# A change to a kernel

A Trainium2 kernel in Tile for eight cores. Each change is traced through the code before it is run; then its result is given, and at the end why.

## The inputs

From the reference program:

~~~python
D_MODEL = 1024
BATCH = 1
SEQ = 1024
DEPTH = 2
N_MIXERS = 2
N_A_LAYERS = (DEPTH + 1) // 2
N_B_LAYERS = DEPTH // 2
CHUNK = 128
GATE_WIDTH = D_MODEL
GATE_GROUPS = 8
GATE_GROUP_DIM = GATE_WIDTH // GATE_GROUPS
WINDOW_DILATIONS = ((128, 1), (512, 4), (2048, 16))
N_DIL_GROUPS = len(WINDOW_DILATIONS)
ATT_HEADS = 8
HEAD_DIM = 64
ATT_WIDTH = ATT_HEADS * HEAD_DIM
N_BUCKETS = 32
MAX_EXACT = N_BUCKETS // 2
REL_MAX_DISTANCE = max(w for w, _ in WINDOW_DILATIONS)
D_FF = 4 * D_MODEL
EPS = 1e-6
NEG_INF = -1e30
kernel_name = "interleaved_gmlp_dilated_attention_trunk"
_drawn_inputs = setup_float32
def setup_float32(seed: int = 0) -> dict:
    key = jax.random.key(0)
    ks = jax.random.split(key, 16)
    f32 = jnp.float32
    nrm = lambda k, shape, s: jax.random.normal(k, shape, f32) * s
    qkv_cols = 3 * N_DIL_GROUPS * ATT_HEADS * HEAD_DIM
    return {
        "x": jax.random.normal(ks[0], (BATCH, SEQ, D_MODEL), f32),
        "mix_norm_g": 1.0 + nrm(ks[1], (DEPTH, D_MODEL), 0.05),
        "mlp_norm_g": 1.0 + nrm(ks[2], (DEPTH, D_MODEL), 0.05),
        "final_norm_g": 1.0 + nrm(ks[3], (D_MODEL,), 0.05),
        "a_w_in": nrm(ks[4], (N_A_LAYERS, D_MODEL, 2 * GATE_WIDTH), D_MODEL ** -0.5),
        "a_ln_g": 1.0 + nrm(ks[5], (N_A_LAYERS, GATE_WIDTH), 0.05),
        "a_ln_b": nrm(ks[6], (N_A_LAYERS, GATE_WIDTH), 0.02),
        "a_w_s": nrm(ks[7], (N_A_LAYERS, GATE_GROUPS, CHUNK, CHUNK), CHUNK ** -0.5),
        "a_b_s": 1.0 + nrm(ks[8], (N_A_LAYERS, GATE_GROUPS, CHUNK), 0.1),
        "a_w_out": nrm(ks[9], (N_A_LAYERS, GATE_WIDTH, D_MODEL), GATE_WIDTH ** -0.5),
        "b_w_qkv": nrm(ks[10], (N_B_LAYERS, D_MODEL, qkv_cols), D_MODEL ** -0.5),
        "b_w_out": nrm(ks[11], (N_B_LAYERS, ATT_WIDTH, D_MODEL), ATT_WIDTH ** -0.5),
        "rel_bias": nrm(ks[12], (N_BUCKETS, N_DIL_GROUPS * ATT_HEADS), 0.5),
        "w_up": nrm(ks[13], (DEPTH, D_MODEL, D_FF), D_MODEL ** -0.5),
        "w_down": nrm(ks[14], (DEPTH, D_FF, D_MODEL), D_FF ** -0.5),
    }
def setup_float32(seed=0):
    import zlib
    import numpy as np
    out = dict(_drawn_inputs(seed))
    spreads = {}
    factors = {'a_ln_g': 2.7, 'a_ln_b': 6.621}
    for name, (base, spread) in spreads.items():
        noise = np.random.default_rng([zlib.crc32(name.encode()), seed]).standard_normal(out[name].shape)
        drawn = base * np.exp(spread * noise) if base else spread * noise
        out[name] = __import__('jax').numpy.asarray(drawn.astype(out[name].dtype))
    for name, factor in factors.items():
        out[name] = (out[name] * factor).astype(out[name].dtype)
    return out
def setup_inputs():
    return {k: jnp.asarray(v).astype(jnp.bfloat16) for k, v in setup_float32(0).items()}
~~~

## The kernel

This version passes the check below. Parts that the changes do not touch are left out, as marked.

~~~python
import contextlib
import math
import ml_dtypes
import numpy as np
from concourse import bass, mybir
from concourse.libnrt import PhysicalAddress
from concourse.kernels.custom_comms.operand import DstId, remote_transfer
BF = mybir.dt.bfloat16
F32 = mybir.dt.float32
I32 = mybir.dt.int32
ACTF = mybir.ActivationFunctionType
ALU = mybir.AluOpType
AX = mybir.AxisListType
POOL = mybir.EngineType.Pool
GROUP = [list(range(8))]
D = 1024
EPS = 1e-6
NEG = -1e30
L0 = L1 = L2 = 383
def input_shard_spec():
    pair = ("core_a", "core_b")
    return {
        "x": (None, pair, None),
        "a_ln_g": (None, "hbm"),
        "a_ln_b": (None, "hbm"),
        "a_w_s": (None, "hbm", None, None),
        "a_b_s": (None, "hbm", None),
        "a_w_out": (None, "hbm", None),
        "w_up": (None, None, "hbm"),
        "w_down": (None, "hbm", None),
    }
def _bucket(dist):
    dist = np.asarray(dist)
    nf = np.maximum(dist, 1).astype(np.float32)
    large = 16 + (np.log(nf / 16) / math.log(2048 / 16) * 16).astype(np.int32)
    return np.where(dist < 16, dist, np.minimum(large, 31))
def _consts():
# ... lines 38 to 49 left out
    def put(col, dist):
        hot[int(_bucket(np.array([dist]))[0]), col] = 1.0
        neg[0, col] = 0.0
# ... lines 53 to 55 left out
    for i in range(L1):
        d = 255 - i
        if 0 <= d <= 128:
            put(L0 + i, 4 * d)
        if d >= 0 and d % 4 == 0:
            put(L0 + L1 + i, 4 * d)
    b = ml_dtypes.bfloat16
    return c.reshape(128, 512).astype(b), hot.astype(b), neg.astype(b)
def kernel(tc, ins, outs):
    nc = tc.nc
    PE, DVE, ACT, SP, GP = nc.tensor, nc.vector, nc.scalar, nc.sync, nc.gpsimd
# ... lines 67 to 72 left out
    def dep(later, earlier):
        tc.add_manual_dep(
            later.ins,
            earlier.ins.name,
            mybir.DependencyInfo(mybir.DependencyClass.Sync, mybir.DependencyReason.DATA),
            reason="queue order",
        )
    def after(later, earlier):
        tc.add_manual_dep(
            later.ins,
            earlier.ins.name,
            mybir.DependencyInfo(mybir.DependencyClass.NoSync, mybir.DependencyReason.DATA),
            reason="engine order",
        )
    with contextlib.ExitStack() as st:
        cp = st.enter_context(tc.sbuf_pool(name="cp", bufs=1))
        wp = st.enter_context(tc.sbuf_pool(name="wp", bufs=20))
        dp = st.enter_context(tc.tile_pool(name="dp", bufs=1, space=bass.MemoryType.DRAM))
        ps = st.enter_context(tc.psum_pool(name="ps", bufs=4))
        pst = contextlib.ExitStack()
        pb_ = [pst.enter_context(tc.psum_pool(name="pac0", bufs=4))]
        cur = [cp]
        def sb(shape, dt, name, tag=None, bufs=None):
            return cur[0].tile(shape, dt, name=name, tag=tag or name, bufs=bufs)
        def keep(shape, dt, name, tag=None, bufs=None):
            return cp.tile(shape, dt, name=name, tag=tag or name, bufs=bufs)
        def mm(shape=(128, 512), dt=F32):
            return ps.tile(list(shape), dt, name="mm", tag="mm", bufs=4)
        def acc():
            return pb_[0].tile([128, 1024], F32, name="acc", tag="acc", bufs=2)
        def acs():
            return [pb_[0].tile([128, 512], F32, name="ac", tag="ac", bufs=4) for _ in range(2)]
        def tr(shape):
            return mm(shape, BF)
        ones = keep([128, 128], BF, "ones")
        DVE.memset(ones[:], 1.0)
        epsc = keep([128, 1], F32, "epsc")
        DVE.memset(epsc[:], EPS)
        zt = keep([128, 512], BF, "zt")
        DVE.memset(zt[:], 0.0)
        def fill(n):
            for _ in range(n):
                PE.matmul(mm()[:], zt[:, 0:128], zt[:], start=True, stop=True)
        warm = keep([128, 1], F32, "warm")
        ACT.activation(warm[:], epsc[:], ACTF.Sqrt)
        fill(10)
        q0p = keep([128, 8, 128], BF, "q0p")
        k0p = keep([128, 8, 128], BF, "k0p")
        qx = [[keep([128, 8, 128], BF, f"q{g}{ab}") for ab in "ab"] for g in (1, 2)]
# ... lines 122 to 130 left out
        ident, permA, permB, tril = (cpk[:, i, :] for i in range(4))
# ... lines 132 to 140 left out
        def piece(out, in_, depth=3):
            d = SP.dma_start(out=out, in_=in_)
            stream.append(d)
            if depth and len(stream) > depth:
                dep(d, stream[-1 - depth])
            return d
        def chunk(t, src, depth=3):
            n = t.shape[1] // 2
            a = piece(t[:, 0:n], src[:, 0:n], depth)
            piece(t[:, n : 2 * n], src[:, n : 2 * n], depth)
            return a
        wuv = ins["a_w_in"][0].rearrange("(kt p) f -> p kt f", p=128)
        wv = [wp.tile([128, 4, 512], BF, name="w", tag="w") for _ in range(2)]
        wu = [wp.tile([128, 4, 512], BF, name="w", tag="w") for _ in range(2)]
        for i in range(2):
            SP.dma_start(out=wv[i][:], in_=wuv[:, 4 * i : 4 * i + 4, bass.ds(par * 512 + 1024, 512)])
        for i in range(2):
            SP.dma_start(out=wu[i][:], in_=wuv[:, 4 * i : 4 * i + 4, bass.ds(par * 512, 512)])
        def bcast(t, row, n, eng):
            eng.dma_start(out=t[:], in_=bass.AP(row.tensor, row.offset, [[0, 128], [1, n]]))
        wsn = sb([128, 4, 128], BF, "wsn")
# ... lines 162 to 172 left out
        wo = [wp.tile([128, 2, 1024], BF, name="w", tag="w") for _ in range(2)]
        for i in range(2):
            chunk(wo[i], wo_d[:, 2 * i : 2 * i + 2, :])
        def load_up(layer):
            up_d = ins["w_up"][layer].rearrange("(kt p) f -> p kt f", p=128)
            up = [wp.tile([128, 8, 256], BF, name="w", tag="w") for _ in range(8)]
            first = None
            for c in range(8):
                a = chunk(up[c], up_d[:, :, 256 * c : 256 * c + 256])
                first = first or a
            return up, first
        def load_dn(layer):
            dn_d = ins["w_down"][layer].rearrange("(m p) n -> p m n", p=128)
            dn = [wp.tile([128, 2, 1024], BF, name="w", tag="w") for _ in range(8)]
            first = None
            for c in range(8):
                a = chunk(dn[c], dn_d[:, 2 * c : 2 * c + 2, :])
                first = first or a
            return dn, first
# ... lines 192 to 201 left out
        def small(n=1, name="sm"):
            uid[0] += 1
            return keep([128, n], F32, f"{name}{uid[0]}")
        def sumsq(src, p0, p1, out):
            n = src.shape[-1]
            ACT.activation(junk[p0:p1, 0:n], src, ACTF.Square, scale=1.0 / 32.0, accum_out=out)
        def rstd_act(ms, p0, p1):
            r = small()
            ACT.activation(r[p0:p1], ms, ACTF.Sqrt, bias=epsc[p0:p1])
            DVE.reciprocal(r[p0:p1], r[p0:p1])
            return r
        def rstd_dve(cols):
            n = len(cols)
            a, x, t = small(n), small(n), small(n)
            for i, m in enumerate(cols):
                DVE.tensor_scalar(a[:, i : i + 1], m, EPS, 256.0, ALU.add, ALU.mult)
            for i in range(n):
                DVE.tensor_scalar(x[:, i : i + 1].bitcast(I32), a[:, i : i + 1].bitcast(I32), -0.5, 0x5F3759DF, ALU.mult, ALU.add)
            for c in (3.0, 12.0):
                for i in range(n):
                    X, T = x[:, i : i + 1], t[:, i : i + 1]
                    DVE.scalar_tensor_tensor(T, X, a[:, i : i + 1], X, ALU.mult, ALU.mult)
                for i in range(n):
                    X, T = x[:, i : i + 1], t[:, i : i + 1]
                    DVE.scalar_tensor_tensor(X, T, c, X, ALU.subtract, ALU.mult)
            return x
        def pair_move(cc, sem, moves):
            for arm in tc.SwitchCoreId([POOL], n=128):
                pd = PhysicalAddress.from_phys(int(arm) ^ 1)
# ... lines 231 to 244 left out
        def pair_send(moves):
            dsts = [d for _, d in moves]
            with tc.collective(replica_groups=GROUP, shared_outs=dsts, sems=1, alternate_barrier_sems=True) as cc:
                pair_move(cc, cc.sems[0], moves)
                return cc.wait_inc(cc.sems[0], 16, acquire=dsts)
        def pair_send2(moves):
            dsts = [d for _, d in moves]
            with tc.collective(replica_groups=GROUP, shared_outs=dsts, sems=len(moves), alternate_barrier_sems=True) as cc:
                for i, m in enumerate(moves):
                    pair_move(cc, cc.sems[i], [m])
                for i, d in enumerate(dsts):
                    cc.wait_inc(cc.sems[i], 16, acquire=[d])
        def chip_send(dst, src, **kw):
            with tc.collective(replica_groups=GROUP, shared_outs=[dst], sems=1, alternate_barrier_sems=True) as cc:
                inc = cc.remote_dma_broadcast_einops(dst, src, remote_sem=cc.sems[0], **kw)
                return cc.wait_inc(cc.sems[0], inc, acquire=[dst])
        gT = keep([128, 32], F32, "gT")
        t = tr([128, 32])
        PE.transpose(t[:], gn[:], ident[0:32, 0:32])
        DVE.tensor_copy(gT[:], t[:])
        def gcol(which, half=None):
            c0 = 8 * which + (4 * half if half is not None else 0)
            n = 4 if half is not None else 8
            return gT[:, c0 : c0 + n].unsqueeze(2).broadcast_to([128, n, 128])
        def to_feat(src, which, half, dst):
            t = tr([128, 4, 128])
            for k in range(4):
                kt = 4 * half + k
                PE.transpose(t[:, k, :], src[:, 128 * kt : 128 * kt + 128], ident)
            return DVE.tensor_tensor(dst, t[:], gcol(which, half), ALU.mult)
# ... lines 275 to 283 left out
        pv = [mm(), mm()]
        def vproj(s, kts):
            for kt in kts:
                PE.matmul(pv[s][:], yta[:, s, kt, :], wv[kt // 4][:, kt % 4, :], start=kt == 0, stop=kt == 7)
# ... lines 288 to 324 left out
        def hs(nh):
            return slice(512 * nh, 512 * nh + 512)
# ... lines 327 to 330 left out
        for nh in range(2):
# ... lines 332 to 358 left out
        for nh in range(2):
# ... lines 360 to 363 left out
        for nh in range(2):
            for ct in range(4):
                PE.matmul(aown[nh][:], pt[0][:, ct, :], wo[ct // 2][:, ct % 2, hs(nh)], start=False, stop=ct == 3)
        def enter_mlp(a, base, layer):
            hT = [keep([128, 8, 128], BF, f"hT{o}_{layer}", f"hT{o}", 1) for o in range(2)]
            for nh in range(2):
                DVE.tensor_tensor(h16[:, hs(nh)], a[nh][:], base[nh], ALU.add)
                last = to_feat(h16, 2 + layer, nh, hT[0][:, 4 * nh : 4 * nh + 4])
            got = pair_send([(hT[0][:], hT[1][:])])
            if layer == 0:
                dep(fdn0, got)
            ss = small(2)
            for nh in range(2):
                after(DVE.tensor_tensor(h[:, hs(nh)], a[nh][:], base[nh], ALU.add), last)
                sumsq(h[:, hs(nh)], 0, 128, ss[:, nh : nh + 1])
            r2 = small()
            DVE.scalar_tensor_tensor(r2[:], ss[:, 0:1], EPS, ss[:, 1:2], ALU.add, ALU.add)
            DVE.reciprocal(r2[:], r2[:])
            if layer == 0:
                ACT.activation(warm[:], r2[:], ACTF.Exp, scale=0.0)
            return hT, r2
        def relu2(dst, p):
            rl = keep([128, 512], BF, "rl", "rl", 2)
            ACT.activation(rl[:], p, ACTF.Relu)
            DVE.tensor_tensor(dst, rl[:].rearrange("p (a b) -> p a b", b=dst.shape[-1]), rl[:].rearrange("p (a b) -> p a b", b=dst.shape[-1]), ALU.mult)
        hT, r2 = enter_mlp(aown, [q[:] for q in recv], 0)
        stA.close()
        cur[0] = st.enter_context(tc.sbuf_pool(name="pb", bufs=1))
        wq = sb([128, 8, 9, 64], BF, "wq")
        wq_d = ins["b_w_qkv"][0].rearrange("(kt p) (c h e) -> p kt c h e", p=128, c=9, h=8)
        for i, c in enumerate((0, 1, 3, 4, 2, 5, 6, 7, 8)):
            piece(wq[:, :, i, :], wq_d[:, :, c, bass.ds(pid, 1), :].rearrange("p k h e -> p k (h e)"))
        gfin = keep([128, D], BF, "gfin")
        bcast(gfin, ins["final_norm_g"][:], D, SP)
        bo = [wp.tile([128, 2, 1024], BF, name="w", tag="w") for _ in range(2)]
        bo_d = ins["b_w_out"][0].rearrange("(ct p) n -> p ct n", p=128)
        for i in range(2):
            chunk(bo[i], bo_d[:, 2 * i : 2 * i + 2, :])
        def bias_tables():
            LT = L0 + L1 + L2
            vec = sb([1, LT], BF, "vec")
            for i in range(3):
                o = L0 * i
                p = mm([1, 512])
                PE.matmul(p[:, 0:L0], rel[:, i : i + 1], hots[:, o : o + L0], start=True, stop=True)
                DVE.tensor_tensor(vec[:, o : o + L0], p[:, 0:L0], negs[:, o : o + L0], ALU.add)
            vecd = dp.tile([1, LT], BF, name="vecd")
            ACT.dma_start(out=vecd[:], in_=vec[:])
            bt0 = sb([128, 256], BF, "bt0")
            vd = vecd[:]
            ACT.dma_start(out=bt0[:], in_=bass.AP(vd.tensor, vd.offset, [[1, 128], [1, 256]]))
            bt12 = sb([128, 2, 352], BF, "bt12")
            for r4 in range(4):
                ACT.dma_start(out=bt12[32 * r4 : 32 * r4 + 32], in_=bass.AP(vd.tensor, vd.offset + L0, [[1, 32], [L1, 2], [1, 352]]))
            return bt0, bt12
        h1 = [keep([128, 16, 128], BF, f"h1_{o}_0", f"h1_{o}", 1) for o in range(2)]
        for o in range(2):
            if o == 1:
                bt0, bt12 = bias_tables()
            for m4 in range(4):
                p = mm([128, 4, 128])
                for mi in range(4):
                    m = 4 * m4 + mi
                    for kt in range(8):
                        PE.matmul(p[:, mi, :], up0[m // 2][:, kt, 128 * (m % 2) : 128 * (m % 2) + 128], hT[o][:, kt, :], start=kt == 0, stop=kt == 7)
                relu2(h1[o][:, 4 * m4 : 4 * m4 + 4, :], p[:].rearrange("p a b -> p (a b)"))
        def down(a, src, dn, nh, ms=range(16), cs=None):
            for m in ms:
                PE.matmul(a[:, 0 : (cs.stop - cs.start) if cs else 512], src[:, m, :], dn[m // 2][:, m % 2, cs or hs(nh)], start=m == 0, stop=m == 15)
# ... lines 433 to 438 left out
        for nh in range(2):
# ... lines 440 to 442 left out
        for nh in range(2):
            DVE.scalar_tensor_tensor(h[:, hs(nh)], rcv[nh][:], r2[:], h[:, hs(nh)], ALU.mult, ALU.add)
        aw = [pb_[0].tile([128, 512], F32, name="ac", tag="ac", bufs=4) for _ in range(4)]
        settle = []
        def leave0(q):
            cs = slice(256 * q, 256 * q + 256)
            DVE.scalar_tensor_tensor(h16[:, cs], aw[q][:, 0:256], r2[:], h[:, cs], ALU.mult, ALU.add)
            t = tr([128, 2, 128])
            for k in range(2):
                kt = 2 * q + k
                PE.transpose(t[:, k, :], h16[:, 128 * kt : 128 * kt + 128], ident)
            last = DVE.tensor_tensor(ysd[q][:], t[:], gT[:, 8 + 2 * q : 10 + 2 * q].unsqueeze(2).broadcast_to([128, 2, 128]), ALU.mult)
            incs.append(cc.remote_dma_broadcast_einops(evs[q], ysd[q][:].rearrange("p k t -> p (k t)"), remote_sem=cc.sems[q], repeat="R p f -> S p R f"))
            if q:
                cc.wait_inc(cc.sems[q - 1], incs[q - 1], acquire=[evs[q - 1]])
            after(DVE.scalar_tensor_tensor(h[:, cs], aw[q][:, 0:256], r2[:], h[:, cs], ALU.mult, ALU.add), last)
            sumsq(h[:, cs], 0, 128, sp2[:, q : q + 1])
        rrow = sb([2, 128], BF, "rrow")
        rall = sb([2, 8, 128], BF, "rall")
        evs = [ev[:, q].rearrange("p r k t -> p r (k t)") for q in range(4)]
        incs = []
        agx = contextlib.ExitStack()
        cc = agx.enter_context(tc.collective(replica_groups=GROUP, shared_outs=evs + [rall[:]], sems=5, alternate_barrier_sems=True))
        for q in range(4):
            cs = slice(256 * q, 256 * q + 256)
            down(aw[q], h1[0], dn0, None, range(0, 8), cs)
            if q:
                leave0(q - 1)
            down(aw[q], h1[0], dn0, None, range(8, 16), cs)
        leave0(3)
        ss = small()
        DVE.tensor_reduce(ss[:], sp2[:], AX.X, ALU.add)
        r = rstd_dve([ss[:]])
        rl2 = sb([128, 2], BF, "rl2")
        DVE.tensor_copy(rl2[:, 0:1], r[:])
        DVE.tensor_tensor(rl2[:, 1:2], r[:], rl2[:, 0:1], ALU.subtract)
        p = mm([2, 128])
        rowm = PE.matmul(p[:], rl2[:], ident, start=True, stop=True)
        ACT.copy(rrow[:], p[:])
        incs.append(cc.remote_dma_broadcast_einops(rall[:], rrow[:], remote_sem=cc.sems[4], repeat="R p f -> S p R f"))
        cc.wait_inc(cc.sems[3], incs[3], acquire=[evs[3]])
        cc.wait_inc(cc.sems[4], incs[4], acquire=[rall[:]])
        agx.close()
        pst.close()
        pb_[0] = pst.enter_context(tc.psum_pool(name="pac1", bufs=2))
        qka = [acc(), acc()]
        qa = [t_[:, 0:512] for t_ in qka]
        ka = [t_[:, 512:1024] for t_ in qka]
        qk2 = [mm(), mm()]
        def toks(kt, b0, b1):
            return ev[:, kt // 2, b0:b1, kt % 2, :]
        def proj(out, w0, nh, kts):
            first = None
            for kt in kts:
                m = PE.matmul(out, wq[:, kt, w0 : w0 + 2, :], toks(kt, 4 * nh, 4 * nh + 4), start=kt == 0, stop=kt == 7)
                first = first or m
            return first
        def proj3(nh, kts):
            first = proj(qa[nh], 0, nh, kts)
            proj(ka[nh], 2, nh, kts)
            proj(qk2[nh][:], 4, nh, kts)
            return first
        for q in range(2):
            for nh in range(2):
                first = proj3(nh, range(2 * q, 2 * q + 2))
        after(rowm, first)
        proj3(0, range(4, 8))
        Rb = sb([128, 8, 128], F32, "Rb")
        rtok = sb([128, 8], F32, "rtok")
        for nh in range(2):
            p = mm([128, 4, 128])
            rm = PE.matmul(p[:], ones[0:2], rall[:, 4 * nh : 4 * nh + 4, :], start=True, stop=True)
            rcp = ACT.copy(Rb[:, 4 * nh : 4 * nh + 4], p[:])
        after(proj3(1, range(4, 8)), rm)
        p = mm([128, 8])
        for b in range(8):
            PE.matmul(p[:, b : b + 1], rall[:, b, :], ones[0:2, 0:1], start=True, stop=True)
        ACT.copy(rtok[:], p[:])
        kx = [sb([128, 2, 8, 32], BF, f"k{g}") for g in (1, 2)]
        def v4(ap):
            return ap.rearrange("p (b r k) -> p b r k", b=4, r=4)
        def evac_q(src, p0, nh, g):
            bs = slice(4 * nh, 4 * nh + 4)
            for r4 in range(4):
                o0 = 64 * (r4 % 2)
                DVE.scalar_tensor_tensor(
                    qx[g][r4 // 2][o0 : o0 + 64, bs, 32 * r4 : 32 * r4 + 32],
                    v4(src)[:, :, r4, :],
                    0.125,
                    Rb[p0 : p0 + 64, bs, 32 * r4 : 32 * r4 + 32],
                    ALU.mult,
                    ALU.mult,
                )
        def evac_k(src, nh, g):
            bs = slice(4 * nh, 4 * nh + 4)
            rv = Rb[64:128, bs, :].rearrange("p b (ab r k) -> p r ab b k", ab=2, r=2)
            sv = src.rearrange("p (b ab r k) -> p r ab b k", b=4, ab=2, r=2)
            for r2_ in range(2):
                DVE.tensor_tensor(kx[g][64 * r2_ : 64 * r2_ + 64, :, bs, :], sv[:, r2_], rv[:, r2_], ALU.mult)
        v0 = sb([128, 8, 64], BF, "v0")
        v12 = sb([128, 4, 2, 2, 64], BF, "v12")
        def evac_qk(nh):
            bs = slice(4 * nh, 4 * nh + 4)
            DVE.scalar_tensor_tensor(q0p[0:64, bs, :], qa[nh][0:64].rearrange("p (b t) -> p b t", b=4), 0.125, Rb[0:64, bs, :], ALU.mult, ALU.mult)
            evac_q(qa[nh][64:128], 64, nh, 0)
            DVE.tensor_tensor(k0p[0:64, bs, :], ka[nh][0:64].rearrange("p (b t) -> p b t", b=4), Rb[0:64, bs, :], ALU.mult)
            evac_k(ka[nh][64:128], nh, 0)
            evac_q(qk2[nh][0:64], 0, nh, 1)
            evac_k(qk2[nh][64:128], nh, 1)
        def values(nh):
            bs = slice(4 * nh, 4 * nh + 4)
            p = mm([128, 4, 128])
            for kt in range(8):
                PE.matmul(p[:], wq[:, kt, 7:9, :], toks(kt, 4 * nh, 4 * nh + 4), start=kt == 0, stop=kt == 7)
            vt = sb([128, 4, 4, 32], BF, "vt", "vt", 2)
            DVE.tensor_tensor(vt[:].rearrange("p r c k -> p c r k"), p[:].rearrange("p c (r k) -> p c r k", r=4), Rb[:, bs, :].rearrange("p c (r k) -> p c r k", r=4), ALU.mult)
            p = mm([128, 4, 64])
            for b in range(4):
                for kt in range(8):
                    PE.matmul(p[:, b, :], toks(kt, 4 * nh + b, 4 * nh + b + 1).rearrange("p b t -> p (b t)"), wq[:, kt, 6, :], start=kt == 0, stop=kt == 7)
            t = tr([128, 4, 128])
            for r4 in range(4):
                PE.transpose(t[:, r4, :], vt[:, r4].rearrange("p c k -> p (c k)"), ident)
            ACT.copy(v12[:, :, nh].rearrange("p r g d -> p r (g d)"), t[:])
            DVE.tensor_tensor(v0[:, bs], p[:], rtok[:, bs].unsqueeze(2).broadcast_to([128, 4, 64]), ALU.mult)
        osb = sb([128, 8, 64], BF, "osb")
        def block(b):
            n = b + 1
            w0 = 256 if b else 128
            nb = 4 if n <= 4 else 8
            nk = 32 * nb
            s0, s1 = 256 - w0, 256 + 2 * nk
            sp = acc()
            j0 = 256 - 32 * n
            g0, g1, g2 = sp[:, s0:256], sp[:, 256 : 256 + nk], sp[:, 256 + nk : s1]
            b0 = bt0[:, 256 - w0 : 256].rearrange("p (b kk r) -> p b r kk", kk=32, r=4)
            PE.matmul(g0, permA, b0, start=True, stop=False)
            if nk == 128:
                PE.matmul(sp[:, 256:s1], permB, bt12[:, :, j0 : j0 + nk], start=False, stop=False)
            else:
                PE.matmul(g1, permB, bt12[:, 0, j0 : j0 + nk], start=False, stop=False)
                PE.matmul(g2, permB, bt12[:, 1, j0 : j0 + nk], start=True, stop=False)
            kb = b - 1 if b else 0
            PE.matmul(g0, q0p[:, b, :], k0p[:, kb : b + 1, :], start=False, stop=False)
            last1 = nk == 128
            for gi, go in enumerate((g1, g2)):
                for ab in range(2):
                    PE.matmul(go, qx[gi][ab][:, b, :], kx[gi][:, ab, 0:nb, :], start=False, stop=ab == 1 and (gi == 1 or nk == 256))
            nm = sb([128, 1], F32, "nm", "nm", 3)
            DVE.tensor_reduce(nm[:], sp[:, s0:s1], AX.X, ALU.max, negate=True)
            pr = sb([128, 768], BF, "pr", "pr", 3)
            den = sb([128, 1], F32, "den", "den", 3)
            wid = s1 - s0
            ACT.activation(pr[:, 0:wid], sp[:, s0:s1], ACTF.Exp, bias=nm[:], accum_out=den[:])
            rden = sb([128, 1], F32, "rden", "rden", 3)
            DVE.reciprocal(rden[:], den[:])
            nt = wid // 128
            t = tr([128, nt, 128])
            for i in range(nt):
                PE.transpose(t[:, i, :], pr[:, 128 * i : 128 * i + 128], ident)
            ptt = sb([128, 6, 128], BF, "ptt", "ptt", 3)
            nv = nt // 2
            DVE.tensor_copy(ptt[:, 0:nv], t[:, 0:nv])
            ACT.copy(ptt[:, nv:nt], t[:, nv:nt])
            op = mm([128, 4, 64])
            tiles = [v0[:, j, :].unsqueeze(1).broadcast_to([128, 4, 64]) for j in range(kb, b + 1)]
            tiles += [v12[:, :, m, g, :] for g in range(2) for m in range(nb // 4)]
            for i, rhs in enumerate(tiles):
                PE.matmul(op[:], ptt[:, i, :], rhs, start=i == 0, stop=i == nt - 1)
            for r4 in range(4):
                rs = slice(32 * r4, 32 * r4 + 32)
                if r4 % 2:
                    ACT.mul(osb[rs, b, :], op[rs, r4, :], rden[rs])
                else:
                    DVE.tensor_scalar(osb[rs, b, :], op[rs, r4, :], rden[rs], None, ALU.mult)
            return rden
        evac_qk(0)
        values(0)
        block(1)
        evac_qk(1)
        block(2)
        block(3)
        values(1)
        for b in (4, 5, 6, 7):
            block(b)
        rden = block(0)
        ACT.activation(warm[:], rden[:], ACTF.Sqrt)
        fill(10)
        oall = sb([128, 8, 64], BF, "oall")
        a2a = chip_send(oall[:], osb[:], rearrange="R p S f -> S p R f")
        t = tr([128, 4, 128])
        for ct in range(4):
            PE.transpose(t[:, ct, :], oall[:, 2 * ct : 2 * ct + 2, :].rearrange("p a b -> p (a b)"), ident)
        ot = sb([128, 4, 128], BF, "ot")
        DVE.tensor_copy(ot[:], t[:])
        pst.close()
        pb_[0] = st.enter_context(tc.psum_pool(name="pac2", bufs=4))
        a = acs()
        for nh in range(2):
            for ct in range(4):
                PE.matmul(a[nh][:], ot[:, ct, :], bo[ct // 2][:, ct % 2, hs(nh)], start=ct == 0, stop=ct == 3)
        up1, f1 = load_up(1)
        dn1, f2 = load_dn(1)
        dep(f1, rcp)
        hT, r2 = enter_mlp(a, [h[:, hs(nh)] for nh in range(2)], 1)
        h1 = [keep([128, 16, 128], BF, f"h1_{e}_1", f"h1_{e}", 1) for e in range(2)]
        fin = sb([128, 2, 8, 512], BF, "fin", "ev", 1)
        ov = outs[0][0].rearrange("(R kk r) (c d) -> r c kk R d", kk=32, r=4, c=2)
        for e in range(2):
            cs = slice(64 * e, 64 * e + 64)
            for o in (0, 1):
                c0 = 64 * o if e == 0 else 64 * (1 - o)
                for m8 in range(2):
                    p = mm([128, 8, 64])
                    for mi in range(8):
                        m = 8 * m8 + mi
                        for kt in range(8):
                            PE.matmul(p[:, mi, :], up1[m // 2][:, kt, 128 * (m % 2) : 128 * (m % 2) + 128], hT[o][:, kt, cs], start=kt == 0, stop=kt == 7)
                    relu2(h1[e][:, 8 * m8 : 8 * m8 + 8, c0 : c0 + 64], p[:].rearrange("p a b -> p (a b)"))
            (p0, p1), (o0, o1) = ((0, 64), (64, 128)) if e == 0 else ((64, 128), (0, 64))
            a = acs()
            hy = keep([128, D], F32, f"hy{e}", "hy", 1)
            cuts = [slice(0, 512), slice(512, 768), slice(768, 1024)]
            sq = small(3)
            a = a + [mm()]
            for i, cs in enumerate(cuts):
                n = cs.stop - cs.start
                snd = keep([128, 512], BF, f"snd1{e}{i}", f"snd{i % 2}", 2)
                rcv = keep([128, 512], BF, f"rcv1{e}{i}", f"rcv{i % 2}", 2)
                down(a[i], h1[e], dn1, None, cs=cs)
                ACT.copy(snd[o0:o1, 0:n], a[i][o0:o1, 0:n])
                pair_send([(snd[o0:o1, 0:n], rcv[p0:p1, 0:n])])
                H = h[p0:p1, cs]
                DVE.scalar_tensor_tensor(H, a[i][p0:p1, 0:n], r2[p0:p1], H, ALU.mult, ALU.add)
                DVE.scalar_tensor_tensor(H, rcv[p0:p1, 0:n], r2[p0:p1], H, ALU.mult, ALU.add)
                sumsq(H, p0, p1, sq[p0:p1, i : i + 1])
# ... lines 679 to 686 left out
            with tc.collective(replica_groups=GROUP, shared_outs=[fin[q, c] for q, c in parts], sems=4, alternate_barrier_sems=True) as cc:
                incs = [cc.remote_dma_broadcast_einops(fin[q, c], y[q, hs(c)], remote_sem=cc.sems[i], repeat="R p f -> S p R f") for i, (q, c) in enumerate(parts)]
                for i, (q, c) in enumerate(parts):
                    cc.wait_inc(cc.sems[i], incs[i], acquire=[fin[q, c]])
            for i, (q, c) in enumerate(parts):
                (SP, ACT)[i % 2].dma_start(out=ov[2 * e + i % 2, c], in_=fin[q, c])
~~~

## The check

Each version is built for the chip and then run in the instruction-level simulator with its race detector on. The run must end, and the outputs must be finite and agree with the reference within bounds. A version can fail by a data race, a semaphore race, a deadlock, NaN or inf, wrong values, a read of memory that it has not written, or a refusal by the build. The simulator fills memory that was never written with NaN and refuses most reads of bytes that still belong to an earlier tile. Tile gives a tile its slot at its first write; tiles of one tag take their slots in the order in which the code first writes them, while other ready work may be reordered; a deadlock over slots is found when the kernel is built.

## Change 1, to the kernel above

~~~diff
--- before.py
+++ after.py
@@ -84,6 +84,18 @@
             mybir.DependencyInfo(mybir.DependencyClass.NoSync, mybir.DependencyReason.DATA),
             reason="engine order",
         )
+    class InOrder:
+        def __init__(self, eng):
+            self.eng, self.prev = eng, None
+        def __getattr__(self, name):
+            call = getattr(self.eng, name)
+            def issue(*args, **kw):
+                i = call(*args, **kw)
+                if self.prev is not None:
+                    after(i, self.prev)
+                self.prev = i
+                return i
+            return issue
     with contextlib.ExitStack() as st:
         cp = st.enter_context(tc.sbuf_pool(name="cp", bufs=1))
         wp = st.enter_context(tc.sbuf_pool(name="wp", bufs=20))
@@ -395,10 +407,6 @@
             piece(wq[:, :, i, :], wq_d[:, :, c, bass.ds(pid, 1), :].rearrange("p k h e -> p k (h e)"))
         gfin = keep([128, D], BF, "gfin")
         bcast(gfin, ins["final_norm_g"][:], D, SP)
-        bo = [wp.tile([128, 2, 1024], BF, name="w", tag="w") for _ in range(2)]
-        bo_d = ins["b_w_out"][0].rearrange("(ct p) n -> p ct n", p=128)
-        for i in range(2):
-            chunk(bo[i], bo_d[:, 2 * i : 2 * i + 2, :])
         def bias_tables():
             LT = L0 + L1 + L2
             vec = sb([1, LT], BF, "vec")
@@ -473,177 +481,234 @@
         ss = small()
         DVE.tensor_reduce(ss[:], sp2[:], AX.X, ALU.add)
         r = rstd_dve([ss[:]])
-        rl2 = sb([128, 2], BF, "rl2")
-        DVE.tensor_copy(rl2[:, 0:1], r[:])
-        DVE.tensor_tensor(rl2[:, 1:2], r[:], rl2[:, 0:1], ALU.subtract)
-        p = mm([2, 128])
-        rowm = PE.matmul(p[:], rl2[:], ident, start=True, stop=True)
-        ACT.copy(rrow[:], p[:])
-        incs.append(cc.remote_dma_broadcast_einops(rall[:], rrow[:], remote_sem=cc.sems[4], repeat="R p f -> S p R f"))
-        cc.wait_inc(cc.sems[3], incs[3], acquire=[evs[3]])
-        cc.wait_inc(cc.sems[4], incs[4], acquire=[rall[:]])
-        agx.close()
+        P, V, A = InOrder(PE), InOrder(DVE), InOrder(ACT)
         pst.close()
-        pb_[0] = pst.enter_context(tc.psum_pool(name="pac1", bufs=2))
+        pb_[0] = pst.enter_context(tc.psum_pool(name="pac1", bufs=2, reuse_waits="tile"))
         qka = [acc(), acc()]
         qa = [t_[:, 0:512] for t_ in qka]
         ka = [t_[:, 512:1024] for t_ in qka]
         qk2 = [mm(), mm()]
         def toks(kt, b0, b1):
             return ev[:, kt // 2, b0:b1, kt % 2, :]
-        def proj(out, w0, nh, kts):
-            first = None
-            for kt in kts:
-                m = PE.matmul(out, wq[:, kt, w0 : w0 + 2, :], toks(kt, 4 * nh, 4 * nh + 4), start=kt == 0, stop=kt == 7)
-                first = first or m
-            return first
-        def proj3(nh, kts):
-            first = proj(qa[nh], 0, nh, kts)
-            proj(ka[nh], 2, nh, kts)
-            proj(qk2[nh][:], 4, nh, kts)
-            return first
-        for q in range(2):
-            for nh in range(2):
-                first = proj3(nh, range(2 * q, 2 * q + 2))
-        after(rowm, first)
-        proj3(0, range(4, 8))
-        Rb = sb([128, 8, 128], F32, "Rb")
+        def proj3(nh, q):
+            for out, w0 in ((qa[nh], 0), (ka[nh], 2), (qk2[nh][:], 4)):
+                for kt in (2 * q, 2 * q + 1):
+                    P.matmul(out, wq[:, kt, w0 : w0 + 2, :], toks(kt, 4 * nh, 4 * nh + 4), start=kt == 0, stop=kt == 7)
+        proj3(0, 0)
+        proj3(1, 0)
+        rl2 = sb([128, 2], BF, "rl2")
+        DVE.tensor_copy(rl2[:, 0:1], r[:])
+        DVE.tensor_tensor(rl2[:, 1:2], r[:], rl2[:, 0:1], ALU.subtract)
+        p = mm([2, 128])
+        P.matmul(p[:], rl2[:], ident, start=True, stop=True)
+        ACT.copy(rrow[:], p[:])
+        incs.append(cc.remote_dma_broadcast_einops(rall[:], rrow[:], remote_sem=cc.sems[4], repeat="R p f -> S p R f"))
+        cc.wait_inc(cc.sems[3], incs[3], acquire=[evs[3]])
+        cc.wait_inc(cc.sems[4], incs[4], acquire=[rall[:]])
+        agx.close()
+        Rb = [sb([128, 4, 128], F32, f"Rb{nh}") for nh in range(2)]
         rtok = sb([128, 8], F32, "rtok")
-        for nh in range(2):
+        qsc = sb([128, 1], F32, "qsc")
+        GP.memset(qsc[0:64], 0.125)
+        GP.memset(qsc[64:128], 1.0)
+        kx = [sb([128, 2, 8, 32], BF, f"k{g}") for g in (1, 2)]
+        v0 = [sb([128, 4, 64], BF, f"v0{nh}") for nh in range(2)]
+        v12 = [sb([128, 4, 2, 64], BF, f"v12{nh}") for nh in range(2)]
+        osb = sb([128, 8, 64], BF, "osb")
+        def scale_rows(nh):
             p = mm([128, 4, 128])
-            rm = PE.matmul(p[:], ones[0:2], rall[:, 4 * nh : 4 * nh + 4, :], start=True, stop=True)
-            rcp = ACT.copy(Rb[:, 4 * nh : 4 * nh + 4], p[:])
-        after(proj3(1, range(4, 8)), rm)
-        p = mm([128, 8])
-        for b in range(8):
-            PE.matmul(p[:, b : b + 1], rall[:, b, :], ones[0:2, 0:1], start=True, stop=True)
-        ACT.copy(rtok[:], p[:])
-        kx = [sb([128, 2, 8, 32], BF, f"k{g}") for g in (1, 2)]
+            P.matmul(p[:], ones[0:2], rall[:, 4 * nh : 4 * nh + 4, :], start=True, stop=True)
+            return A.copy(Rb[nh][:], p[:])
         def v4(ap):
             return ap.rearrange("p (b r k) -> p b r k", b=4, r=4)
-        def evac_q(src, p0, nh, g):
+        def put_q(src, p0, nh, g, mul):
             bs = slice(4 * nh, 4 * nh + 4)
             for r4 in range(4):
                 o0 = 64 * (r4 % 2)
-                DVE.scalar_tensor_tensor(
-                    qx[g][r4 // 2][o0 : o0 + 64, bs, 32 * r4 : 32 * r4 + 32],
-                    v4(src)[:, :, r4, :],
-                    0.125,
-                    Rb[p0 : p0 + 64, bs, 32 * r4 : 32 * r4 + 32],
-                    ALU.mult,
-                    ALU.mult,
-                )
-        def evac_k(src, nh, g):
+                mul(qx[g][r4 // 2][o0 : o0 + 64, bs, 32 * r4 : 32 * r4 + 32], v4(src)[:, :, r4, :], Rb[nh][p0 : p0 + 64, :, 32 * r4 : 32 * r4 + 32])
+        def put_k(src, nh, g, eng):
             bs = slice(4 * nh, 4 * nh + 4)
-            rv = Rb[64:128, bs, :].rearrange("p b (ab r k) -> p r ab b k", ab=2, r=2)
+            rv = Rb[nh][64:128].rearrange("p b (ab r k) -> p r ab b k", ab=2, r=2)
             sv = src.rearrange("p (b ab r k) -> p r ab b k", b=4, ab=2, r=2)
             for r2_ in range(2):
-                DVE.tensor_tensor(kx[g][64 * r2_ : 64 * r2_ + 64, :, bs, :], sv[:, r2_], rv[:, r2_], ALU.mult)
-        v0 = sb([128, 8, 64], BF, "v0")
-        v12 = sb([128, 4, 2, 2, 64], BF, "v12")
-        def evac_qk(nh):
+                eng.tensor_tensor(kx[g][64 * r2_ : 64 * r2_ + 64, :, bs, :], sv[:, r2_], rv[:, r2_], ALU.mult)
+        def put_qk(nh):
             bs = slice(4 * nh, 4 * nh + 4)
-            DVE.scalar_tensor_tensor(q0p[0:64, bs, :], qa[nh][0:64].rearrange("p (b t) -> p b t", b=4), 0.125, Rb[0:64, bs, :], ALU.mult, ALU.mult)
-            evac_q(qa[nh][64:128], 64, nh, 0)
-            DVE.tensor_tensor(k0p[0:64, bs, :], ka[nh][0:64].rearrange("p (b t) -> p b t", b=4), Rb[0:64, bs, :], ALU.mult)
-            evac_k(ka[nh][64:128], nh, 0)
-            evac_q(qk2[nh][0:64], 0, nh, 1)
-            evac_k(qk2[nh][64:128], nh, 1)
-        def values(nh):
-            bs = slice(4 * nh, 4 * nh + 4)
+            raw = sb([128, 512], F32, "raw", "raw", 1)
+            A.mul(raw[:], qk2[nh][:], qsc[:])
+            put_k(raw[64:128], nh, 1, GP)
+            put_q(raw[0:64], 0, nh, 1, lambda o, a, b: GP.tensor_tensor(o, a, b, ALU.mult))
+            put_k(ka[nh][64:128], nh, 0, V)
+            put_q(qa[nh][64:128], 64, nh, 0, lambda o, a, b: V.scalar_tensor_tensor(o, a, 0.125, b, ALU.mult, ALU.mult))
+            V.tensor_tensor(k0p[0:64, bs, :], ka[nh][0:64].rearrange("p (b t) -> p b t", b=4), Rb[nh][0:64], ALU.mult)
+            V.scalar_tensor_tensor(q0p[0:64, bs, :], qa[nh][0:64].rearrange("p (b t) -> p b t", b=4), 0.125, Rb[nh][0:64], ALU.mult, ALU.mult)
+        def val_feat(nh):
             p = mm([128, 4, 128])
             for kt in range(8):
-                PE.matmul(p[:], wq[:, kt, 7:9, :], toks(kt, 4 * nh, 4 * nh + 4), start=kt == 0, stop=kt == 7)
+                P.matmul(p[:], wq[:, kt, 7:9, :], toks(kt, 4 * nh, 4 * nh + 4), start=kt == 0, stop=kt == 7)
+            return p
+        def val_feat_out(nh, p):
             vt = sb([128, 4, 4, 32], BF, "vt", "vt", 2)
-            DVE.tensor_tensor(vt[:].rearrange("p r c k -> p c r k"), p[:].rearrange("p c (r k) -> p c r k", r=4), Rb[:, bs, :].rearrange("p c (r k) -> p c r k", r=4), ALU.mult)
+            V.tensor_tensor(vt[:].rearrange("p r c k -> p c r k"), p[:].rearrange("p c (r k) -> p c r k", r=4), Rb[nh][:].rearrange("p c (r k) -> p c r k", r=4), ALU.mult)
+            return vt
+        def val_tok(nh):
             p = mm([128, 4, 64])
             for b in range(4):
                 for kt in range(8):
-                    PE.matmul(p[:, b, :], toks(kt, 4 * nh + b, 4 * nh + b + 1).rearrange("p b t -> p (b t)"), wq[:, kt, 6, :], start=kt == 0, stop=kt == 7)
+                    P.matmul(p[:, b, :], toks(kt, 4 * nh + b, 4 * nh + b + 1).rearrange("p b t -> p (b t)"), wq[:, kt, 6, :], start=kt == 0, stop=kt == 7)
+            return p
+        def val_tok_out(nh, p):
+            V.tensor_tensor(v0[nh][:], p[:], rtok[:, 4 * nh : 4 * nh + 4].unsqueeze(2).broadcast_to([128, 4, 64]), ALU.mult)
+        def val_turn(nh, vt):
             t = tr([128, 4, 128])
             for r4 in range(4):
-                PE.transpose(t[:, r4, :], vt[:, r4].rearrange("p c k -> p (c k)"), ident)
-            ACT.copy(v12[:, :, nh].rearrange("p r g d -> p r (g d)"), t[:])
-            DVE.tensor_tensor(v0[:, bs], p[:], rtok[:, bs].unsqueeze(2).broadcast_to([128, 4, 64]), ALU.mult)
-        osb = sb([128, 8, 64], BF, "osb")
-        def block(b):
-            n = b + 1
+                P.transpose(t[:, r4, :], vt[:, r4].rearrange("p c k -> p (c k)"), ident)
+            A.copy(v12[nh][:].rearrange("p r g d -> p r (g d)"), t[:])
+        pr, rden, ptA, ptB, spx = {}, {}, {}, {}, {}
+        def dims(b):
             w0 = 256 if b else 128
-            nb = 4 if n <= 4 else 8
-            nk = 32 * nb
-            s0, s1 = 256 - w0, 256 + 2 * nk
-            sp = acc()
-            j0 = 256 - 32 * n
+            nb = 4 if b < 4 else 8
+            return w0, nb, 32 * nb, 256 - w0, 256 + 64 * nb
+        def S(b):
+            w0, nb, nk, s0, s1 = dims(b)
+            spx[b] = sp = acc()
+            j0 = 256 - 32 * (b + 1)
             g0, g1, g2 = sp[:, s0:256], sp[:, 256 : 256 + nk], sp[:, 256 + nk : s1]
             b0 = bt0[:, 256 - w0 : 256].rearrange("p (b kk r) -> p b r kk", kk=32, r=4)
-            PE.matmul(g0, permA, b0, start=True, stop=False)
+            P.matmul(g0, permA, b0, start=True, stop=False)
             if nk == 128:
-                PE.matmul(sp[:, 256:s1], permB, bt12[:, :, j0 : j0 + nk], start=False, stop=False)
+                P.matmul(sp[:, 256:s1], permB, bt12[:, :, j0 : j0 + nk], start=False, stop=False)
             else:
-                PE.matmul(g1, permB, bt12[:, 0, j0 : j0 + nk], start=False, stop=False)
-                PE.matmul(g2, permB, bt12[:, 1, j0 : j0 + nk], start=True, stop=False)
+                P.matmul(g1, permB, bt12[:, 0, j0 : j0 + nk], start=False, stop=False)
+                P.matmul(g2, permB, bt12[:, 1, j0 : j0 + nk], start=True, stop=False)
             kb = b - 1 if b else 0
-            PE.matmul(g0, q0p[:, b, :], k0p[:, kb : b + 1, :], start=False, stop=False)
-            last1 = nk == 128
+            P.matmul(g0, q0p[:, b, :], k0p[:, kb : b + 1, :], start=False, stop=False)
             for gi, go in enumerate((g1, g2)):
                 for ab in range(2):
-                    PE.matmul(go, qx[gi][ab][:, b, :], kx[gi][:, ab, 0:nb, :], start=False, stop=ab == 1 and (gi == 1 or nk == 256))
-            nm = sb([128, 1], F32, "nm", "nm", 3)
-            DVE.tensor_reduce(nm[:], sp[:, s0:s1], AX.X, ALU.max, negate=True)
-            pr = sb([128, 768], BF, "pr", "pr", 3)
+                    P.matmul(go, qx[gi][ab][:, b, :], kx[gi][:, ab, 0:nb, :], start=False, stop=ab == 1 and (gi == 1 or nk == 256))
+        nms = {}
+        def top(b):
+            w0, nb, nk, s0, s1 = dims(b)
+            nms[b] = sb([128, 1], F32, "nm", "nm", 3)
+            V.tensor_reduce(nms[b][:], spx[b][:, s0:s1], AX.X, ALU.max, negate=True)
+        def ex(b):
+            w0, nb, nk, s0, s1 = dims(b)
+            pr[b] = sb([128, 768], BF, "pr", "pr", 3)
             den = sb([128, 1], F32, "den", "den", 3)
-            wid = s1 - s0
-            ACT.activation(pr[:, 0:wid], sp[:, s0:s1], ACTF.Exp, bias=nm[:], accum_out=den[:])
-            rden = sb([128, 1], F32, "rden", "rden", 3)
-            DVE.reciprocal(rden[:], den[:])
-            nt = wid // 128
+            A.activation(pr[b][:, 0 : s1 - s0], spx[b][:, s0:s1], ACTF.Exp, bias=nms[b][:], accum_out=den[:])
+            rden[b] = sb([128, 1], F32, "rden", "rden", 3)
+            return den
+        def T(b, den):
+            w0, nb, nk, s0, s1 = dims(b)
+            nt = (s1 - s0) // 128
+            nv = nt // 2
             t = tr([128, nt, 128])
             for i in range(nt):
-                PE.transpose(t[:, i, :], pr[:, 128 * i : 128 * i + 128], ident)
-            ptt = sb([128, 6, 128], BF, "ptt", "ptt", 3)
+                P.transpose(t[:, i, :], pr[b][:, 128 * i : 128 * i + 128], ident)
+            ptA[b] = sb([128, 3, 128], BF, "ptA", "ptA", 2)
+            ptB[b] = sb([128, 3, 128], BF, "ptB", "ptB", 2)
+            V.tensor_copy(ptA[b][:, 0:nv], t[:, 0:nv])
+            A.copy(ptB[b][:, 0 : nt - nv], t[:, nv:nt])
+            V.reciprocal(rden[b][:], den[:])
+        def PV(b):
+            w0, nb, nk, s0, s1 = dims(b)
+            nt = (s1 - s0) // 128
             nv = nt // 2
-            DVE.tensor_copy(ptt[:, 0:nv], t[:, 0:nv])
-            ACT.copy(ptt[:, nv:nt], t[:, nv:nt])
-            op = mm([128, 4, 64])
-            tiles = [v0[:, j, :].unsqueeze(1).broadcast_to([128, 4, 64]) for j in range(kb, b + 1)]
-            tiles += [v12[:, :, m, g, :] for g in range(2) for m in range(nb // 4)]
-            for i, rhs in enumerate(tiles):
-                PE.matmul(op[:], ptt[:, i, :], rhs, start=i == 0, stop=i == nt - 1)
-            for r4 in range(4):
-                rs = slice(32 * r4, 32 * r4 + 32)
-                if r4 % 2:
-                    ACT.mul(osb[rs, b, :], op[rs, r4, :], rden[rs])
-                else:
-                    DVE.tensor_scalar(osb[rs, b, :], op[rs, r4, :], rden[rs], None, ALU.mult)
-            return rden
-        evac_qk(0)
-        values(0)
-        block(1)
-        evac_qk(1)
-        block(2)
-        block(3)
-        values(1)
-        for b in (4, 5, 6, 7):
-            block(b)
-        rden = block(0)
-        ACT.activation(warm[:], rden[:], ACTF.Sqrt)
-        fill(10)
+            lhs = [ptA[b][:, i, :] for i in range(nv)] + [ptB[b][:, i, :] for i in range(nt - nv)]
+            op = mm([128, 64])
+            n0 = w0 // 128
+            v0t = [v0[j // 4][:, j % 4, :] for j in range(b + 1 - n0, b + 1)]
+            if n0 == 2:
+                parts = list(zip(lhs[0:2], v0t))
+            else:
+                parts = [(lhs[0][64 * i : 64 * i + 64], v0t[0][64 * i : 64 * i + 64]) for i in range(2)]
+            P.matmul(op[:], *parts[0], start=True, stop=False)
+            gm = [(g, m) for g in range(2) for m in range(nb // 4)]
+            for i, (g, m) in enumerate(gm):
+                for r4 in range(4):
+                    rs = slice(32 * r4, 32 * r4 + 32)
+                    P.matmul(op[rs], lhs[n0 + i][:, rs], v12[m][:, r4, g, :], start=False, stop=False)
+            P.matmul(op[:], *parts[1], start=False, stop=True)
+            V.tensor_scalar(osb[:, b, :], op[:], rden[b][:], None, ALU.mult)
+        proj3(0, 1)
+        proj3(0, 2)
+        rcp = scale_rows(0)
+        p = mm([128, 8])
+        for b in range(8):
+            P.matmul(p[:, b : b + 1], rall[:, b, :], ones[0:2, 0:1], start=True, stop=True)
+        A.copy(rtok[:], p[:])
+        scale_rows(1)
+        proj3(0, 3)
+        put_qk(0)
+        vf = val_feat(0)
+        vtok = val_tok(0)
+        vt = val_feat_out(0, vf)
+        val_tok_out(0, vtok)
+        S(1)
+        top(1)
+        e1 = ex(1)
+        val_turn(0, vt)
+        proj3(1, 1)
+        T(1, e1)
+        S(2)
+        top(2)
+        e2 = ex(2)
+        proj3(1, 2)
+        PV(1)
+        T(2, e2)
+        S(3)
+        top(3)
+        e3 = ex(3)
+        proj3(1, 3)
+        PV(2)
+        put_qk(1)
+        vf = val_feat(1)
+        T(3, e3)
+        vt = val_feat_out(1, vf)
+        vtok = val_tok(1)
+        val_tok_out(1, vtok)
+        PV(3)
+        den = {}
+        S(4)
+        top(4)
+        den[4] = ex(4)
+        S(5)
+        val_turn(1, vt)
+        top(5)
+        seq = [4, 5, 6, 7, 0]
+        for i, b in enumerate(seq):
+            T(b, den[b])
+            if i + 1 < 5:
+                den[seq[i + 1]] = ex(seq[i + 1])
+            if i + 2 < 5:
+                S(seq[i + 2])
+                top(seq[i + 2])
+            PV(b)
+        bo = [wp.tile([128, 2, 1024], BF, name="w", tag="w") for _ in range(2)]
+        bo_d = ins["b_w_out"][0].rearrange("(ct p) n -> p ct n", p=128)
+        fbo = None
+        for i in range(2):
+            f = chunk(bo[i], bo_d[:, 2 * i : 2 * i + 2, :])
+            fbo = fbo or f
+        dep(fbo, rcp)
+        up1, f1 = load_up(1)
+        dn1, f2 = load_dn(1)
+        A.activation(warm[:], den[0][:], ACTF.Sqrt)
+        for _ in range(10):
+            P.matmul(mm()[:], zt[:, 0:128], zt[:], start=True, stop=True)
         oall = sb([128, 8, 64], BF, "oall")
         a2a = chip_send(oall[:], osb[:], rearrange="R p S f -> S p R f")
         t = tr([128, 4, 128])
         for ct in range(4):
-            PE.transpose(t[:, ct, :], oall[:, 2 * ct : 2 * ct + 2, :].rearrange("p a b -> p (a b)"), ident)
+            P.transpose(t[:, ct, :], oall[:, 2 * ct : 2 * ct + 2, :].rearrange("p a b -> p (a b)"), ident)
         ot = sb([128, 4, 128], BF, "ot")
         DVE.tensor_copy(ot[:], t[:])
         pst.close()
-        pb_[0] = st.enter_context(tc.psum_pool(name="pac2", bufs=4))
+        pb_[0] = st.enter_context(tc.psum_pool(name="pac2", bufs=4, reuse_waits="tile"))
         a = acs()
         for nh in range(2):
             for ct in range(4):
                 PE.matmul(a[nh][:], ot[:, ct, :], bo[ct // 2][:, ct % 2, hs(nh)], start=ct == 0, stop=ct == 3)
-        up1, f1 = load_up(1)
-        dn1, f2 = load_dn(1)
-        dep(f1, rcp)
         hT, r2 = enter_mlp(a, [h[:, hs(nh)] for nh in range(2)], 1)
         h1 = [keep([128, 16, 128], BF, f"h1_{e}_1", f"h1_{e}", 1) for e in range(2)]
         fin = sb([128, 2, 8, 512], BF, "fin", "ev", 1)
~~~

### Trace

1. Hunks in order.
 - A class `InOrder` chains an engine's calls with `after` (NoSync).
 - The early `bo` load (tag `w`, 20 slots) is removed.
 - The rewritten middle moves `rl2`/`rrow`/`rall` behind two projection trips and puts `pst.close()` before `agx.close()`. It adds `reuse_waits="tile"` to `pac1`, splits `Rb`, `v0`, `v12`, and adds `qsc`, `raw`, `ptA`, `ptB`.
 - GP now does group 2's q and k. `block` becomes `S`/`top`/`ex`/`T`/`PV`; `op` shrinks to [128,64].
 - `bo`, `up1`, `dn1` load after the blocks, and `dep(fbo, rcp)` replaces `dep(f1, rcp)`. `pac2` also gets `reuse_waits`.

2. Are `ev` bytes read before they arrive? `proj3(0, 0)` and `proj3(1, 0)` use kt 0 and 1, hence `ev[:, 0]`; `leave0(1)` already did `cc.wait_inc(cc.sems[0], ...)` with acquire of `evs[0]`. `proj3(0, 1)` uses `evs[1]` and `proj3(0, 2)` uses `evs[2]`, waited in `leave0(2)` and `leave0(3)`. `proj3(0, 3)` uses `evs[3]`, whose wait precedes it in code, as does that for `rall`. All five increments keep their own semaphore and one wait each. The order is sound.

3. Do the projections remain complete? For nh 0 the q trips are 0,1,2,3; for nh 1 they are 0, then 1, 2, 3 between blocks. `start=kt == 0` falls on the first and `stop=kt == 7` on the last. `qa`, `ka` occupy separate 2 KiB banks, so each start clears only its own bank. `put_qk(0)` follows `proj3(0, 3)` and `put_qk(1)` follows `proj3(1, 3)`. Complete.

4. Could `acc` (2 slots) deadlock against the P chain? `qka[0]` and `qka[1]` fill both. `S(1)` needs `qka[0]`'s slot, released by `put_qk(0)` on V; its inputs come from earlier P work. `S(2)` comes while `qka[1]` is live, since `put_qk(1)` needs `proj3(1, 3)`, later on P. The scheduler allocates from a free pool, so `S(2)` takes the slot of sp1, free after `top(1)` and `ex(1)`; neither needs later P work. `S(3)` takes sp2's. `S(4)`, `S(5)` use sp3's and `qka[1]`'s. In the loop, i=0: `T(4)`, `ex(5)`, `S(6)` with sp4 read by `ex(4)`; i=2: `S(0)` after `ex(6)`; i=4 only `T(0)`, `PV(0)`. No cycle; a strict ring of slots would have closed one, but that is not how free slots are described.

5. The same question for `mm` (4 slots). `qk2[0]`, `qk2[1]`, row p, `scale_rows(0)`'s p make four; rtok's p reuses the row p's slot after `ACT.copy(rrow...)`, which is not in the A chain. `scale_rows(1)` follows A's reads. `vf`, `vtok` use the two free slots while `qk2[0]` returns after `A.mul(raw...)`, needing only `proj3(0, 3)`. Later, `qk2[1]`, vf(1), t3, vtok(1): `qk2[1]` is released by A in `put_qk(1)`, ahead of `T(3)`'s copy; vf goes to V. For op3, t3 is read by V and A before `val_tok_out`. Each release depends on earlier P work only.

6. Chains on V and A together: V order is `top(1)`, then T(1)'s copy and reciprocal, `top(2)`, `PV(1)`; A order is Exp(1), v12 copy, T(1)'s copy, Exp(2). Exp(1) needs `nms[1]`; the v12 copy needs P's `val_turn(0)`; `T(1)` needs Exp(1). Every edge points backwards in code. `raw` has one slot: the second `A.mul` waits for GP's reads of the first, which need only Rb0 and raw. That also closes.

7. Are GP's operands legal? It reads `raw` and `Rb[nh]`, both SBUF; the PSUM tile `qk2` is read by ACT, so the Trainium skill's rule on PSUM, that GpSimd has no port to it, is kept. `raw[64:128]` pairs with `Rb[nh][64:128]`, `raw[0:64]` with `[0:64]`. Some outputs start 64 partitions away from the inputs, for instance `kx[1][0:64]` from 64:128; the Trainium skill does not say whether a GpSimd elementwise output may start elsewhere. This stays a residual risk. Scale: `qsc` is 0.125 on 0:64, 1.0 on 64:128, both memset; q2 gets 0.125·R and k2 gets R, as before.

8. `PV` shapes. b=0: nt=3, nv=1, `ptA` one tile, `ptB` two, `lhs[1]`, `lhs[2]` for g 0 and 1. b=3: nt=4, nv=2. b=7: nt=6, nv=3, gm order (0,0),(0,1),(1,0),(1,1) matches score columns g1 then g2. `op[rs]` gets `lhs[:, rs].T @ v12[m][:, r4, g]`, which is what was previously picked as `op[rs, r4]`. v0 indices: b=4 uses `v0[0][:,3]`, `v0[1][:,0]`, written by then.

9. Do the accumulation bits hold? The first matmul writes all 128 partitions × 64 columns with start, clearing and setting all four quadrants; per the Trainium skill's PSUM page later flagless writes add per quadrant and column. The 32-row outputs start at 0, 32, 64, 96, legal column tiles.

10. For b=0 the first half contracts partitions 0:64 and the second 64:128, different row tiles into one bank, which the Trainium skill says can collide since queue order does not cover row tiles. Are they adjacent? Between them stand eight matmuls over all 128 rows, which share row groups with both halves; so the two half tiles never run side by side. Column tiles among the eight are disjoint partitions, which is allowed.

11. Weights: `bo`, `up1`, `dn1` need 18 of 20 `w` slots; older tiles were last read by first-layer matmuls earlier on PE. `fbo` waits on `rcp`, the A.copy of `scale_rows(0)`, which waits on no load from this group. The first reader of `bo` is after its load in code.

12. Space and small tiles: `raw` +2048, `qsc` about +32, `ptA`/`ptB` 3072 against `ptt` 4608, so about +544 bytes per partition. `ptA` has 2 slots: `T(6)` follows `PV(4)`. `den[0]` is the last den, so the Sqrt read is of live bytes. `nm`, `pr` with 3 slots are read by earlier chained work. `osb` has all eight columns before `chip_send`.

13. Weighing: no certain fault appears. The riskiest access is `S(2)`'s third-generation `acc` tile while `qka[1]` is live, closed by `ex(1)` reading sp1 before it and by allocation from free slots. Left open are the `reuse_waits` argument, whose builder meaning is not printed, and GP's shifted output partitions. The forecast is a pass.

Verdict before the run: it passes the check (chance of passing: 77 in 100).

### Result

The version failed with a data race.

~~~text
concourse.bass_interp.WorkerRaceCondition: Worker process crashed during simulation: 1 (exit code 1), 2 (exit code 1), 3 (exit code 1), 4 (exit code 1), 5 (exit code 1), 6 (exit code 1), 7 (exit code 1), 8 (exit code 1)
Worker 1 raised bass_rust.PsumBankConflict: PSUM bank conflict (core 0): PE WRITE(mm_2308) and the earlier PE WRITE(mm_2308) both use PSUM bank 2, partitions 0-31, and nothing orders them: the earlier instruction is PE instruction #1672 and engine PE is only synchronized with PE instructions through #1670. PSUM collision: two Tensor Engine matmuls from different row tiles (stationary operands at SBUF partitions 0 and 64, tiling mode 64x128) write the same PSUM bank quadrant (partitions 0-127 and 0-127) without ordering. The PE array runs different row tiles of one tiling mode concurrently; on  [cut]
Prior Instruction I-2309 :  PE Matmult out=[dt.float32@mm_2308_set:[[64, 128], [1, 64]]] in=[dt.bfloat16@v00_1798_set:[[256, 64], [1, 64]], dt.bfloat16@ptA_2303_set:[[384, 64], [1, 128]]] start_tensor_calc=True stop_tensor_calc=False tile_size=(64, 128) tile_position=(0, 0) ldweights=False  layer=timed_kernel
Current Instruction I-2318 :  PE Matmult out=[dt.float32@mm_2308_set:[[64, 128], [1, 64]]] in=[dt.bfloat16@v00_1798_set+16384:[[256, 64], [1, 64]], dt.bfloat16@ptA_2303_set+24576:[[384, 64], [1, 128]]] start_tensor_calc=False stop_tensor_calc=True tile_size=(64, 128) tile_position=(64, 0) ldweights=False  update:S[PE_88]+=10 layer=timed_kernel
Prior Instruction Traceback:
File "kernel.py", line 686, in kernel
PV(b)
File "kernel.py", line 625, in PV
P.matmul(op[:], *parts[0], start=True, stop=False)
File "kernel.py", line 93, in issue
i = call(*args, **kw)
~~~

## Trying a fix

Core 0's message, cut after "on", names two PE writes of `mm_2308`, the `op` tile, in PSUM bank 2. I-2309 has tile_position (0, 0) and I-2318 (64, 0), both of tile size (64, 128). Their `ptA` and `v00` operands start at partitions 0 and 64 (offsets 24576 = 64*384 and 16384 = 64*256). Only `PV(0)` makes them: `w0` is 128, `n0` is 1, and the added `parts = [(lhs[0][64 * i ...` halves the contraction. The eight matmuls of the `gm` loop between give queue order only; step 10 wrongly took them as enough. The repair can contract all 128 rows at once, yet keep an opening and a closing write over all of `op`. A zero product from `zt` closes it without a wait. No other printed contraction is split into row tiles on one bank.

~~~diff
--- before.py
+++ after.py
@@ -622,5 +622,5 @@
                 parts = list(zip(lhs[0:2], v0t))
             else:
-                parts = [(lhs[0][64 * i : 64 * i + 64], v0t[0][64 * i : 64 * i + 64]) for i in range(2)]
+                parts = [(lhs[0], v0t[0]), (zt[:, 0:128], zt[:, 0:64])]
             P.matmul(op[:], *parts[0], start=True, stop=False)
             gm = [(g, m) for g in range(2) for m in range(nb // 4)]
~~~

Both full-width writes of `PV(0)` now start at row 0 with 128 rows, the form `PV(1)` to `PV(7)` already use, so no 64-row tile remains. The second adds exact zeros from the live, written `zt`, with the same matmul count, slots and space. The remaining risk lies in code not yet reached: the closing of `pac1`, the reuse of `ev` by `fin`, and the early weight loads. Their printed orderings look sound, so a pass is likely. Chance of passing: 86 in 100.

The patched version passed the check.

The run confirms that the 64-row tiles were the fault; the patched version was not run on a chip. The patch cures it: `PV(0)` contracts 128 rows in one matmul, and the `zt` product changes no sum. Given up is the split of the `v0` term around the eight matmuls that each contract 128 rows and write 32 partitions, with one matmul now adding only zeros. The other projections and blocks keep their form, and no other printed line needs mending.

## Why change 1 failed

The Trainium skill's PSUM page decides it: TensorE writes from different row tiles of one tiling mode into one bank and quadrant need an ordering that queue position does not give. The old `block` contracted all 128 partitions of `ptt` for every tile, b = 0 included.

Harm on a chip is unclear: that page reports error 1004 or wrong sums for such writes, but also says that matmuls start and complete in program order.

The trace in hindsight. Step 10 found the exact pair, then closed it wrongly: "so the two half tiles never run side by side." That inference rests on no stated rule. The same step had just cited that queue order does not cover row tiles, and the eight matmuls are only queue order.

The printed code showed the rest: `after` uses `DependencyClass.NoSync`, and nothing makes the second half wait for the first.

Step 13 then declared no certain fault and ranked an `acc` slot as riskiest, leaving this pair out altogether. The two points it left open, the `reuse_waits` argument and GP's shifted output partitions, stand unchanged in the patched version, which passed the check. The counts in steps 8 and 12 hold on recount.

To carry over. When matmuls from different row tiles of one tiling mode write the same PSUM bank and quadrant, whether or not they belong to one contraction, look for a real synchronization between the row tiles; queue position, NoSync edges and full-row matmuls in between did not count as one for this check.
